# A change to a kernel

A Trainium2 kernel in Tile. Each change is traced through the code before it is run; then its result is given, and at the end why.

## The inputs

From the reference program:

~~~python
D_MODEL = 2048
BATCH = 1
SEQ = 256
DEPTH = 2
RMS_EPS = 1e-6
CONV_WIDTH = 4
LRU_WIDTH = D_MODEL
LRU_BLOCKS = 16
LRU_BLOCK = LRU_WIDTH // LRU_BLOCKS
LRU_C = 8.0
MLSTM_WIDTH = D_MODEL
MLSTM_HEADS = 8
MLSTM_HEAD_DIM = MLSTM_WIDTH // MLSTM_HEADS
MLSTM_QKV_BLOCK = 4
MLSTM_QKV_BLOCKS = MLSTM_WIDTH // MLSTM_QKV_BLOCK
MLSTM_CHUNK = 128
MLSTM_GN_EPS = 1e-6
EVEN_MIX = LRU_WIDTH + MLSTM_WIDTH
RWKV_WIDTH = 2 * D_MODEL
RWKV_HEAD_DIM = 64
RWKV_HEADS = RWKV_WIDTH // RWKV_HEAD_DIM
RWKV_DECAY_RANK = 96
RWKV_A_RANK = 96
RWKV_GN_EPS = 64e-5
kernel_name = 'hybrid_rglru_mlstm_rwkv7'
_first_inputs = setup_inputs
_narrow_inputs = setup_inputs
~~~

The reference program's inputs, by name, type and shape:

~~~text
x: float32 [1, 256, 2048]
l0_norm_pre: float32 [2048]
l0_w_in: float32 [2048, 8192]
l0_lru_conv_w: float32 [4, 2048]
l0_lru_conv_b: float32 [2048]
l0_lru_wa: float32 [16, 128, 128]
l0_lru_ba: float32 [2048]
l0_lru_wx: float32 [16, 128, 128]
l0_lru_bx: float32 [2048]
l0_lru_lambda: float32 [2048]
l0_m_conv_w: float32 [4, 2048]
l0_m_conv_b: float32 [2048]
l0_m_wq: float32 [512, 4, 4]
l0_m_wk: float32 [512, 4, 4]
l0_m_wv: float32 [512, 4, 4]
l0_m_wi: float32 [6144, 8]
l0_m_bi: float32 [8]
l0_m_wf: float32 [6144, 8]
l0_m_bf: float32 [8]
l0_m_skip: float32 [2048]
l0_m_gn: float32 [2048]
l0_w_out: float32 [4096, 2048]
l0_norm_post: float32 [2048]
l1_norm_pre: float32 [2048]
l1_w_in: float32 [2048, 16384]
l1_mu_rkv: float32 [12288]
l1_mu_w: float32 [2048]
l1_mu_a: float32 [2048]
l1_w0: float32 [4096]
l1_w1: float32 [2048, 96]
l1_w2: float32 [96, 4096]
l1_a0: float32 [4096]
l1_a1: float32 [2048, 96]
l1_a2: float32 [96, 4096]
l1_k_k: float32 [4096]
l1_k_a: float32 [4096]
l1_r_k: float32 [64, 64]
l1_gn_g: float32 [4096]
l1_gn_b: float32 [4096]
l1_w_out: float32 [4096, 2048]
l1_norm_post: float32 [2048]
~~~

## The kernel

This version passes the check below. Parts that the changes do not touch are left out, as marked.

~~~python
from contextlib import ExitStack
import concourse.bass as bass
import concourse.tile as tile
from concourse import mybir
from concourse._compat import with_exitstack
F32 = mybir.dt.float32
F32R = mybir.dt.float32r
AF = mybir.ActivationFunctionType
ALU = mybir.AluOpType
ADD, SUB, MUL, MAX, MIN = ALU.add, ALU.subtract, ALU.mult, ALU.max, ALU.min
P = 128
T = 256
D = 2048
KD = D // P
MIX = 2 * D
KM = MIX // P
EPS = 1e-6
GN0_EPS = 1e-6
GN1_EPS = 64e-5
# ... lines 20 to 28 left out
    at, out = 0, {}
# ... lines 30 to 32 left out
    return out, at
O0, NV0 = _offsets(V0)
O1, NV1 = _offsets(V1)
# ... lines 36 to 48 stand in the diff
    def add(self, gen, lane=0):
        if not self.lanes[lane]:
            self.ready[lane] = max(self.ready[lane], self.now)
        self.lanes[lane].append(gen)
        return gen
    def advance(self, i):
        try:
# ... lines 56 to 61 stand in the diff
        for i, q in enumerate(self.lanes):
            while q and self.ready[i] <= self.now:
                self.advance(i)
    def pending(self, gen):
        return any(gen in q for q in self.lanes)
# ... lines 67 to 72 stand in the diff
    def __init__(self, tc, eng):
        self.tc, self.eng, self.last = tc, eng, None
    def _chain(self, r):
        ins = getattr(r, "ins", r)
        if self.last is not None:
            self.tc.add_manual_dep(ins, self.last.name, mybir.DependencyInfo(
                mybir.DependencyClass.NoSync, mybir.DependencyReason.DATA), reason="order")
        self.last = ins
        return r
    def matmul(self, *a, **k):
        return self._chain(self.eng.matmul(*a, **k))
    def transpose(self, **k):
        return self._chain(self.eng.transpose(**k))
@with_exitstack
def two_layers(ctx, tc, x, gpost, cst, selc, v0, v1, w_in0, w_out0, w_in1, w_out1, lruw, qkvw,
               wif, gbias, lora1, lora2, out, dbg=None):
# ... lines 89 to 95 stand in the diff
    hp = ctx.enter_context(tc.tile_pool(name="hp", bufs=8))
    yp = ctx.enter_context(tc.tile_pool(name="yp", bufs=8))
    wp = ctx.enter_context(tc.tile_pool(name="wp", bufs=2))
    sp = ctx.enter_context(tc.tile_pool(name="small", bufs=2))
    pg = ctx.enter_context(tc.tile_pool(name="pg", bufs=4, space=PS))
    pm = ctx.enter_context(tc.tile_pool(name="pm", bufs=4, space=PS))
    dr = ctx.enter_context(tc.tile_pool(name="dr", bufs=1, space=bass.MemoryType.DRAM))
    def gbank():
        return pg.tile([P, 512], F32, name="gb", tag="gb")
# ... lines 105 to 113 stand in the diff
    x1d = dr.tile([4, P, 2, 512], F32, name="x1d")
    def activ(o, i, f, scale=1.0, bias=0.0, acc=None):
        if acc is None:
            act.activation(out=o, in_=i, func=f, scale=scale, bias=bias)
        else:
            act.activation(out=o, in_=i, func=f, scale=scale, bias=bias, accum_out=acc)
    vref = {}
    def vs0(name, i):
        return vref[0][:, O0[name][0] + i:O0[name][0] + i + 1]
    def va0(name):
        return vref[0][:, O0[name][0]:O0[name][0] + O0[name][1]]
    def split_w(raw, w=512):
        hi = wp.tile([P, 2, 512], F32R, name="whi", tag="whi", bufs=HI_BUFS)
        lo = wp.tile([P, 2, 512], F32R, name="wlo", tag="wlo", bufs=LO_BUFS)
        with tc.high_priority(offset=AHEAD):
            act.copy(hi[:, :, 0:w], raw[:, :, 0:w])
            dve.tensor_tensor(lo[:, :, 0:w], raw[:, :, 0:w], hi[:, :, 0:w].bitcast(F32), SUB)
        return hi, lo
    def load_w(src):
        raw = wp.tile([P, 2, 512], F32, name="raw", tag="raw", bufs=RAW_BUFS)
        nc.sync.dma_start(raw, src.rearrange("p (k f) -> p k f", k=2))
        return raw
    def in_mms(banks, hi, lo, pc, npieces, h, nft, rate):
        def mm(part, kk, f, hx, first=False, last=False):
            pe.matmul(banks[f // 2][:, (f % 2) * T:(f % 2 + 1) * T], lhsT=part[:, kk, f * P:(f + 1) * P], rhs=hx,
                      start=first, stop=last, skip_group_check=True)
        hs = [tuple(t[:, (2 * pc + kk) % 4, :] for t in h[(2 * pc + kk) // 4]) for kk in range(2)]
        for kk in range(2):
# ... lines 142 to 151 left out
    def in_proj(wsrc, h, rate):
        banks = [gbank(), gbank()]
        for pc in range(8):
            raw = load_w(wsrc[pc])
            hi, lo = split_w(raw)
            in_mms(banks, hi, lo, pc, 8, h, 4, rate)
        return banks
    def half(banks, f):
        return banks[f // 2][:, (f % 2) * T:(f % 2 + 1) * T]
    def split_y(src, yl):
        yh = hp.tile([P, 4, T], F32R, name="yh", tag="hp")
# ... lines 163 to 182 stand in the diff
            for pc in range(14):
                piece(c, pc, pair[c])
        wv_.drain()
        finish()
        for c in range(2):
            for pc in range(14, 16):
                piece(c, pc, pair[c])
# ... lines 190 to 218 stand in the diff
                    activ(hh[:, i, :], bf, AF.Copy, scale=g(4 * c + i))
                    dve.scalar_tensor_tensor(hl[:, i, :], bf, g(4 * c + i), hh[:, i, :].bitcast(F32), MUL, SUB)
            h.append((hh, hl))
        return h
    def conv(o, u, w, b):
        activ(o, u, AF.Identity, scale=w[3], bias=b)
# ... lines 225 to 238 left out
    def silu2(banks, sz):
        for b in range(2):
            bk = banks[b].rearrange("p (a t) -> p a t", a=2)
            s = sz[:, 2 * b:2 * b + 2, :]
# ... lines 243 to 286 stand in the diff
        gbs = c0.tile([8, 2], F32, name="gbs")
        nc.sync.dma_start(vec1, v1)
        d0 = c0.tile([P, 8, 16], F32, name="d0")
# ... lines 290 to 385 left out
        gt = c0.tile([8, 8, T], F32, name="gt")
        gf, gi, e, r1, r2, r3, aj, Mt = (gt[:, i, :] for i in range(8))
        aT = c0.tile([P, 4, 8], F32, name="aT")
        def gates():
            gs = s0.tile([40, T], F32, name="gs", tag="gs", bufs=1)
            act.copy(gs, gacc[64:104, :])
            dve.tensor_tensor(gs, gs, gacc[0:40, :], ADD)
            act.copy(gf, gs[32:40, :])
            dve.tensor_scalar(gf, gf, gbs[:, 1:2], None, ADD)
# ... lines 395 to 401 stand in the diff
            onesr = s0.tile([8, T], F32, name="onesr", tag="onesr", bufs=1)
            pool.memset(onesr, 1.0)
            dve.tensor_tensor_scan(r1, onesr, gf, 0.0, MUL, ADD)
# ... lines 405 to 411 stand in the diff
                    pe.transpose(out=b[:, (2 * i + tt) * 8:(2 * i + tt + 1) * 8], in_=src[:, tt * P:(tt + 1) * P], identity=ident[0:8, 0:8])
            dve.tensor_copy(aT[:, 0:2, :], b[:, 0:16].rearrange("p (a h) -> p a h", a=2))
            activ(aT[:, 2:4, :], b[:, 16:32].rearrange("p (a h) -> p a h", a=2), AF.Exp, scale=-1.0)
# ... lines 415 to 429 stand in the diff
            pe.matmul(nb[1][:, 0:257], lhsT=Dt[:, T:384], rhs=vtok[:, 1, hd, :], start=False, stop=True)
            st = s0.tile([P, 2, 6], F32, name="st", tag="st")
            mv = s0.tile([P, 2, 2], F32, name="mv", tag="mv")
# ... lines 433 to 454 left out
            for f in range(2):
                i = 2 * hd + f
                xm2 = xm2s[i // 4][:, i % 4, :]
                sk = s0.tile([P, T], F32, name="sk", tag="sk")
                activ(sk, xm2, AF.Copy, scale=hskip[:, i:i + 1])
                dve.scalar_tensor_tensor(xm2, b[:, f * T:(f + 1) * T], vs0("gn", i), sk, MUL, ADD)
# ... lines 461 to 467 stand in the diff
                b = mbank()
                pe.matmul(b[:, 0:T], lhsT=lwv[:, f, 0, :], rhs=yc[:, f, :], start=True, stop=True, skip_group_check=True)
                pe.matmul(b[:, T:2 * T], lhsT=lwv[:, f, 1, :], rhs=yc[:, f, :], start=False, stop=True, skip_group_check=True)
# ... lines 471 to 489 left out
        for c in range(4):
            banks = in_proj(w_in0[(8 + c) * 8:(9 + c) * 8], h, L0A / 10)
            wv_.drain(prev)
# ... lines 493 to 498 left out
        for c in range(4):
# ... lines 500 to 502 left out
            if c == 0:
                wv_.drain(prev)
# ... lines 505 to 511 left out
            banks = in_proj(w_in0[(4 + c) * 8:(5 + c) * 8], h, L0B / 10)
            wv_.drain(g1_)
# ... lines 514 to 518 left out
        for c in range(4):
            banks = in_proj(w_in0[(12 + c) * 8:(13 + c) * 8], h, L0B / 10)
            wv_.drain(heads[c])
            sz = t4("sz")
            silu2(banks, sz)
            ys = xm2s[c]
# ... lines 525 to 527 left out
            for i in range(8):
                nc.sync.dma_start(dbg["y0"][:, 4 * i:4 * i + 4, :], y0[i])
        def get_y(g):
# ... lines 531 to 550 stand in the diff
                nc.sync.dma_start(dbg["h1l"][:, 4 * c:4 * c + 4, :], h[c][1].bitcast(F32))
    with ExitStack() as l1:
        c1 = l1.enter_context(tc.tile_pool(name="c1", bufs=1))
        g1 = l1.enter_context(tc.tile_pool(name="g1", bufs=1))
# ... lines 555 to 557 left out
        def vs(name, i):
            return vec1[:, O1[name][0] + i:O1[name][0] + i + 1]
        def va(name):
            return vec1[:, O1[name][0]:O1[name][0] + O1[name][1]]
        def gt(name, tag, shape=(4, T), dt=F32, bufs=1):
            return g1.tile([P, *shape], dt, name=name, tag=tag, bufs=bufs)
        def t4(name, shape=(4, T), dt=F32, parts=P):
            return g1.tile([parts, *shape], dt, name=name, tag="t4", bufs=T1_BUFS)
# ... lines 566 to 578 left out
            dve.tensor_copy(zA[lo_], va("kk")[lo_])
            dve.tensor_copy(zB[hi_], va("kk")[hi_])
        tables()
        hid = c1.tile([96, 2, T], F32, name="hid")
        def loras():
            banks = [gbank(), gbank()]
            for pc in range(8):
                raw = wp.tile([P, 2, 512], F32, name="raw", tag="raw", bufs=RAW_BUFS)
# ... lines 587 to 593 left out
                hi, lo = split_w(wb, 384)
# ... lines 595 to 605 left out
        def shifted(banks, sec, g, o):
            for f in range(4):
                i = sec * 32 + 4 * g + f
                u = half(banks, f)
# ... lines 610 to 617 stand in the diff
            for f in range(4):
                i = 4 * g + f
                b = mbank()
# ... lines 621 to 625 left out
                yield 0.9
            dve.tensor_scalar(th, th, 1.0, None, ADD)
            for f in range(4):
# ... lines 629 to 639 stand in the diff
            for f in range(4):
                activ(sq[:, f, :], kt[:, f, :], AF.Square, scale=vs("kk", 4 * g + f))
            yield 2.4
            b = mbank()
            for f in range(4):
                for cp in range(2):
# ... lines 646 to 652 stand in the diff
                    dve.tensor_scalar(Gn[64 * hd:64 * hd + 64, :, par::2], bv[64 * par:64 * par + 64, :, :, hd], 1e-24, -2.0, MAX, MUL)
# ... lines 654 to 659 stand in the diff
            dve.tensor_tensor(kP, kt, iP, MUL)
            for f in range(4):
                i = 4 * g + f
                dve.scalar_tensor_tensor(AR[:, f, :, 0:64], c4(kt[:, f, :]), vs("kk", i), Pe[:, 4 * f:4 * f + 4, 0:64], MUL, MUL)
                for half_, s_, b_, z_ in ((0, sA, bA, zA), (1, sB, bB, zB)):
                    xx = g1.tile([P, T], F32, name="xx", tag="xx", bufs=3)
                    zz = g1.tile([P, T], F32, name="zz", tag="xx", bufs=3)
                    activ(xx, fa[:, f, :], AF.Identity, scale=col(s_, i), bias=col(b_, i))
                    activ(zz, kP[:, f, :], AF.Copy, scale=col(z_, i))
# ... lines 669 to 681 stand in the diff
                ab = [mbank(), mbank()]
                for c in range(4):
                    for hd in range(2):
                        hr = slice(64 * hd, 64 * hd + 64)
                        pe.matmul(ab[hd][:, 128 * c:128 * c + 128], lhsT=BK[hr, f, c, :], rhs=AR[hr, f, c, :],
                                  start=(c == 0), stop=True, skip_group_check=True)
                b = mbank()
                for c in range(4):
                    pe.transpose(out=b[:, c * P:(c + 1) * P], in_=BK[:, f, c, :], identity=ident)
# ... lines 691 to 709 stand in the diff
            pool.memset(Tf[:, 0:1024:33], 1.0)
            for q in range(2):
                qs = slice(32 * q, 32 * q + 32)
                dve.transpose(out=Ab[qs].rearrange("p i j -> p (i j)"), in_=Am[qs, 32 * q:32 * q + 32, :])
# ... lines 714 to 723 stand in the diff
                qs = slice(32 * q, 32 * q + 32)
                dve.transpose(out=TT[qs, :, 32 * q:32 * q + 32].rearrange("p m i -> p i m"), in_=Tb[qs])
                yield 1.2
# ... lines 727 to 732 stand in the diff
                zb = mbank()
                for m in ms:
                    pe.matmul(zb[32:64, 32 * (m % 16):32 * (m % 16) + 32], lhsT=Amm[0:32, m, 32:64], rhs=ZT[0:32, m, :],
                              start=(m % 16 == 0), stop=True, skip_group_check=True)
                act.copy(ZT[32:64, 16 * hf:16 * hf + 16, :], zb[32:64, :].rearrange("p (m c) -> p m c", m=16))
                yield 1.0
                tb = mbank()
                for m in ms:
                    pe.matmul(tb[0:32, 32 * (m % 16):32 * (m % 16) + 32], lhsT=ZT[32:64, m, :], rhs=TT[32:64, m, 32:64],
                              start=(m % 16 == 0), stop=True, skip_group_check=True)
                act.copy(TT[0:32, 16 * hf:16 * hf + 16, 32:64], tb[0:32, :].rearrange("p (m c) -> p m c", m=16))
                yield 1.0
            TTv = TT.rearrange("p (f h c) i -> p f h c i", f=4, h=2)
            act.copy(TTv[64:128, :, 0, :, :].rearrange("p f c i -> p f (c i)"), TTv[0:64, :, 1, :, :].rearrange("p f c i -> p f (c i)"))
# ... lines 747 to 770 stand in the diff
                    for hd in range(2):
                        os = slice(64 * (1 - hd), 64 * (1 - hd) + 64)
                        act.copy(UV[os, 2 * cp + ev, :, hd, :], bv[rs, :, hd, :])
# ... lines 774 to 788 stand in the diff
                for f in range(4):
                    for hd in range(2):
                        hr = slice(64 * hd, 64 * hd + 64)
                        kr = slice(0, P) if c else slice(64 * (1 - hd), 64 * (1 - hd) + 64)
# ... lines 793 to 798 left out
                for f in range(4):
                    for hd in range(2):
                        hr = slice(64 * hd, 64 * hd + 64)
                        pe.matmul(ub[hr, f * 64:(f + 1) * 64], lhsT=TTv[hr, f, 0, c, :], rhs=Ws[hr, f, :],
                                  start=(f == 0), stop=True, skip_group_check=True)
                for hd in range(2):
                    hr = slice(64 * hd, 64 * hd + 64)
# ... lines 806 to 808 left out
                Sp = St
                if c < 3:
                    sb = mbank()
                    for f in range(4):
                        for hd in range(2):
                            hr = slice(64 * hd, 64 * hd + 64)
# ... lines 815 to 823 left out
                        dve.tensor_tensor(Sn, sv, pcb, MUL)
                    for hd in range(2):
                        hr = slice(64 * hd, 64 * hd + 64)
# ... lines 827 to 920 stand in the diff
            for c in range(4):
                nc.sync.dma_start(xa[:, c, :, :], x1d[c])
                x1t[c] = xa[:, c, :, :]
        ogt = []
# ... lines 925 to 940 stand in the diff
        w.reshape(k // 256, 2, 128, n // 512, 512).transpose(3, 0, 2, 1, 4).reshape(-1, 128, 1024))
def _layout(np, a):
# ... lines 943 to 945 left out
    cst = np.zeros((128, NC), f)
# ... lines 947 to 954 left out
    sel = np.zeros((8, 8, 128), f)
# ... lines 956 to 975 left out
    gpost = np.stack([np.broadcast_to(a[n].reshape(4, 1, 512), (4, 128, 512)) for n in ("l0_norm_post", "l1_norm_post")])
# ... lines 977 to 983 left out
def kernel(**inputs):
# ... lines 985 to 992 left out
    for name, arr in zip(_NAMES, _layout(_np, a)):
        arr = _np.ascontiguousarray(arr)
        arrays[f"in_{name}_dram"] = arr
        args.append(nc.dram_tensor(f"in_{name}_dram", arr.shape, _mybir.dt.from_np(arr.dtype), kind="ExternalInput").ap())
    args.append(nc.dram_tensor("out_0_dram", (256, 2048), _mybir.dt.from_np(_np.dtype("float32")), kind="ExternalOutput").ap())
# ... lines 998 to 1002 left out
~~~

## The check

Each version is built for the chip and then run in the instruction-level simulator with its race detector on. The run must end, and the outputs must be finite and agree with the reference within bounds. A version can fail by a data race, a semaphore race, a deadlock, NaN or inf, wrong values, a read of memory that it has not written, or a refusal by the build. The simulator fills memory that was never written with NaN and refuses most reads of bytes that still belong to an earlier tile. Tile gives a tile its slot at its first write; tiles of one tag take their slots in the order in which the code first writes them, while other ready work may be reordered; a deadlock over slots is found when the kernel is built.

## Change 1, to the kernel above

~~~diff
--- before.py
+++ after.py
@@ -36,13 +36,15 @@
 C_ID, C_RM, C_RST, C_S2, C_BIG, C_BLK, C_BO = 0, 128, 256, 512, 514, 642, 674
 NC1, NC = 514, 802
 RAW_BUFS, HI_BUFS, LO_BUFS = 3, 2, 2
-T0_BUFS, T1_BUFS = 10, 4
+T0_BUFS, T1_BUFS = 9, 3
 AHEAD, RATE1 = 1000, 10
 RK, RR, RV, RZ, L0A, L0B = 10, 10, 10, 10, 10, 10
-PZ, PT, PY, PW, PU = 0, 0, 0, 0, 0
+PZ, IV = 10, 21
+DBG, NLAST = 0, 3
 ORDER = 1
 class Weave:
-    def __init__(self, lanes):
+    def __init__(self, tc, lanes):
+        self.tc = tc
         self.lanes = [[] for _ in range(lanes)]
         self.ready = [0.0] * lanes
         self.now = 0.0
@@ -56,6 +58,8 @@
             w = next(self.lanes[i][0])
             self.ready[i] = max(self.ready[i], self.now - 1.0) + (0.5 if w is None else w)
         except StopIteration:
+            if DBG:
+                print("end", self.lanes[i][0].__name__, round(self.now, 1))
             self.lanes[i].pop(0)
     def tick(self, dt):
         self.now += dt
@@ -67,6 +71,8 @@
     def drain(self, gen=None):
         while any(self.lanes) if gen is None else self.pending(gen):
             t = min(r for q, r in zip(self.lanes, self.ready) if q)
+            if DBG:
+                print("drain", gen.__name__ if gen else None, round(self.now, 1), [[x.__name__ for x in q] for q in self.lanes])
             self.now = max(self.now, t)
             self.tick(0.0)
 class InOrder:
@@ -89,7 +95,7 @@
     nc = tc.nc
     act, dve, pool, pe = nc.scalar, nc.vector, nc.gpsimd, nc.tensor
     PS = bass.MemoryType.PSUM
-    wv_ = Weave(3)
+    wv_ = Weave(tc, 3)
     if ORDER:
         pe = InOrder(tc, pe)
     base = ctx.enter_context(tc.tile_pool(name="base", bufs=1))
@@ -105,9 +111,9 @@
     def mbank():
         return pm.tile([P, 512], F32, name="mb", tag="mb")
     cs = base.tile([P, NC1], F32, name="cs")
-    nc.sync.dma_start(cs, cst[:, 0:NC1])
     ident = cs[:, C_ID:C_ID + 128]
-    bonesr = base.tile([P, P], F32R, name="bonesr")
+    bones = base.tile([P, P], F32, name="bones")
+    centre = base.tile([P, P], F32, name="centre")
     vec1 = base.tile([P, NV1], F32, name="vec1")
     mhalf = base.tile([P, 16], F32, name="mhalf")
     pool.memset(mhalf, -0.5)
@@ -163,20 +169,22 @@
         act.copy(yh, src)
         dve.tensor_tensor(yl, src, yh.bitcast(F32), SUB)
         return yh, yl
-    def out_proj(wsrc, get_y, evac, rate, finish):
+    def out_proj(wsrc, get_y, evac, rate, finish, after):
         ys = {}
-        def piece(c, pc, banks):
+        def mm(c, pc, hi, lo, part, kk, tt, bank):
+            k = 2 * pc + kk
+            pe.matmul(bank, lhsT=ys[k // 4][part % 2][:, k % 4, tt * P:(tt + 1) * P], rhs=(hi, hi, lo)[part][:, kk, :],
+                      start=(k == 0 and part == 0), stop=(k == KM - 1 and part == 2))
+        def weights(c, pc):
             if pc // 2 not in ys:
                 ys[pc // 2] = get_y(pc // 2)
-            raw = load_w(wsrc[c * 16 + pc])
-            hi, lo = split_w(raw)
+            return split_w(load_w(wsrc[c * 16 + pc]))
+        def piece(c, pc, banks):
+            hi, lo = weights(c, pc)
             for part in range(3):
                 for kk in range(2):
-                    k = 2 * pc + kk
-                    yy = ys[k // 4][part % 2][:, k % 4, :]
                     for tt in range(2):
-                        pe.matmul(banks[tt], lhsT=yy[:, tt * P:(tt + 1) * P], rhs=(hi, hi, lo)[part][:, kk, :],
-                                  start=(k == 0 and part == 0), stop=(k == KM - 1 and part == 2))
+                        mm(c, pc, hi, lo, part, kk, tt, banks[tt])
                     wv_.tick(0.44 * rate)
         pair = [[gbank(), gbank()] for _ in range(2)]
         for c in range(2):
@@ -190,29 +198,45 @@
             evac(c, pair[c])
         for c in range(2, 4):
             banks = [gbank(), gbank()]
-            for pc in range(16):
+            split = 16 - NLAST if c == 3 else 16
+            for pc in range(split):
                 piece(c, pc, banks)
-            evac(c, banks)
+            if c == 2:
+                evac(c, banks)
+                continue
+            last = [(pc, *weights(c, pc)) for pc in range(split, 16)]
+            for tt in range(2):
+                for pc, hi, lo in last:
+                    for part in range(3):
+                        for kk in range(2):
+                            mm(c, pc, hi, lo, part, kk, tt, banks[tt])
+                with tc.high_priority(offset=2 * AHEAD):
+                    evac(c, banks, (tt,))
+                    after(tt)
     def rstd(ss):
-        ms = sp.tile([P, 2], F32, name="ms", tag="ms")
+        ms = sp.tile([P, 1], F32, name="ms", tag="ms")
         dve.tensor_reduce(ms, ss, mybir.AxisListType.X, ADD)
         dve.tensor_scalar(ms, ms, 1.0 / D, EPS, MUL, ADD)
-        rs = sp.tile([P, 2], F32, name="rs", tag="rs")
-        pool.tensor_tensor(rs, ms, mhalf[:, 0:2], ALU.pow)
+        rs = sp.tile([P, 1], F32, name="rs", tag="rs")
+        pool.tensor_tensor(rs, ms, mhalf[:, 0:1], ALU.pow)
         return rs
-    def to_features(xs, rs, g):
+    def sums(n):
+        return [sp.tile([P, 4], F32, name=f"{n}{tt}", tag=f"{n}{tt}") for tt in range(2)]
+    def scale(ss):
+        d = sp.tile([P, P], F32, name="dg", tag="dg")
+        dve.tensor_scalar(d, ident, rstd(ss), None, MUL)
+        return d
+    def to_features(xs, dg, g):
         h = []
         for c in range(4):
-            for tt in range(2):
-                dve.tensor_scalar(xs[c][:, tt, :], xs[c][:, tt, :], rs[:, tt:tt + 1], None, MUL)
             hh = hp.tile([P, 4, T], F32R, name="hh", tag="hp")
             hl = hp.tile([P, 4, T], F32R, name="hl", tag="hp")
             for f2 in range(2):
                 b = mbank()
-                for f in range(2):
-                    for tt in range(2):
-                        pe.transpose(out=b[:, f * T + tt * P:f * T + (tt + 1) * P],
-                                     in_=xs[c][:, tt, (2 * f2 + f) * P:(2 * f2 + f + 1) * P], identity=ident)
+                for tt in range(2):
+                    for f in range(2):
+                        pe.matmul(b[:, f * T + tt * P:f * T + (tt + 1) * P], lhsT=xs[c][:, tt, (2 * f2 + f) * P:(2 * f2 + f + 1) * P],
+                                  rhs=dg[tt], start=(tt == 0 and f == 0), stop=True, skip_group_check=True)
                 for f in range(2):
                     i = 2 * f2 + f
                     bf = b[:, f * T:(f + 1) * T]
@@ -243,44 +267,47 @@
             activ(s, bk, AF.Tanh, scale=0.5)
             dve.scalar_tensor_tensor(s, s, 1.0, bk, ADD, MUL)
     def residual(layer, tile_of):
-        ss = sp.tile([P, 2, 4], F32, name="ss", tag="ss")
-        og = []
-        def evac(c, banks):
-            gp = tile_of("gp")
-            nc.sync.dma_start(gp[:, 0, :], gpost[layer, c])
-            o = tile_of("og")
-            sc = gp[:, 1, :]
-            for tt in range(2):
-                activ(sc, banks[tt], AF.Square, acc=ss[:, tt, c:c + 1])
-                dve.tensor_tensor(o[:, tt, :], banks[tt], gp[:, 0, :], MUL)
-            og.append(o)
+        ss = sums("sq")
+        og, gps = [], []
+        def evac(c, banks, tts=(0, 1)):
+            if len(og) == c:
+                gps.append(tile_of("gp"))
+                nc.sync.dma_start(gps[c][:, 0, :], gpost[layer, c])
+                og.append(tile_of("og"))
+            for tt in tts:
+                activ(gps[c][:, 1, :], banks[tt], AF.Square, acc=ss[tt][:, c:c + 1])
+                dve.tensor_tensor(og[c][:, tt, :], banks[tt], gps[c][:, 0, :], MUL)
         return ss, og, evac
     with ExitStack() as l0:
         c0 = l0.enter_context(tc.tile_pool(name="c0", bufs=1))
-        cs0 = c0.tile([P, NC - NC1], F32, name="cs0")
-        nc.sync.dma_start(cs0, cst[:, NC1:NC])
-        bigm = cs0[:, 0:128]
-        blk = cs0[:, 128:160]
-        act.copy(bonesr, cs0[:, 160:288])
-        vec0 = vref[0] = c0.tile([P, NV0], F32, name="vec0")
         tp = l0.enter_context(tc.tile_pool(name="t0", bufs=T0_BUFS))
         s0 = l0.enter_context(tc.tile_pool(name="s0", bufs=2))
         def t4(name):
             return tp.tile([P, 4, T], F32, name=name, tag="t4")
         def t5(name):
             return tp.tile([P, 2, 512], F32, name=name, tag="t4")
-        ss = sp.tile([P, 2, 4], F32, name="ss", tag="ss")
-        xs = []
-        for c in range(4):
-            xq = t5("xq")
-            nc.sync.dma_start(xq, x[:, c * 512:(c + 1) * 512].rearrange("(a p) d -> p a d", p=P))
-            xs.append(xq)
+        def load_x(name):
+            xs = []
+            for c in range(4):
+                xs.append(t5(name))
+                nc.sync.dma_start(xs[c], x[:, c * 512:(c + 1) * 512].rearrange("(a p) d -> p a d", p=P))
+            return xs
+        xs = load_x("xq")
+        nc.sync.dma_start(cs, cst[:, 0:NC1])
+        cs0 = c0.tile([P, NC - NC1], F32, name="cs0")
+        nc.sync.dma_start(cs0, cst[:, NC1:NC])
+        bigm = cs0[:, 0:128]
+        blk = cs0[:, 128:160]
+        act.copy(bones, cs0[:, 160:288])
+        dve.scalar_tensor_tensor(centre, bones, -1.0 / 64.0, ident, MUL, ADD)
+        vec0 = vref[0] = c0.tile([P, NV0], F32, name="vec0")
         nc.sync.dma_start(vec0, v0)
+        ss = sums("s0")
         for c in range(4):
             sq = t5("sq")
             for tt in range(2):
-                activ(sq[:, tt, :], xs[c][:, tt, :], AF.Square, acc=ss[:, tt, c:c + 1])
-        h = to_features(xs, rstd(ss), lambda i: vs0("pre", i))
+                activ(sq[:, tt, :], xs[c][:, tt, :], AF.Square, acc=ss[tt][:, c:c + 1])
+        h = to_features(xs, [scale(ss[tt]) for tt in range(2)], lambda i: vs0("pre", i))
         wiff = c0.tile([P, 48, 40], F32, name="wif")
         qkvs = c0.tile([P, 4, 16, 4], F32, name="qkvs")
         sel = c0.tile([8, 8, P], F32, name="sel")
@@ -395,7 +422,7 @@
             dve.tensor_scalar(r1, gf, -1.0, None, MUL)
             dve.tensor_tensor(e, gf, r1, MAX)
             activ(e, e, AF.Exp, scale=-1.0)
-            yield 1.5
+            yield 4.0
             lp = log1p_of(e, (r1, r2, r3))
             dve.scalar_tensor_tensor(gf, gf, 0.0, lp, MIN, SUB)
             yield 4.5
@@ -405,7 +432,7 @@
             dve.scalar_tensor_tensor(aj, gs[0:8, :], gbs[:, 0:1], r1, ADD, SUB)
             dve.tensor_tensor_scan(Mt, aj, aj, 0.0, MAX, MAX)
             dve.tensor_tensor(r2, r1, Mt, ADD)
-            yield 5.0
+            yield 7.0
             b = mbank()
             for i, src in enumerate((aj, r2)):
                 for tt in range(2):
@@ -415,15 +442,14 @@
             yield 1.2
         def head(hd):
             b = mbank()
-            pe.matmul(b[:, 0:T], lhsT=sel[:, hd, :], rhs=Mt, start=True, stop=False, skip_group_check=True)
-            pe.matmul(b[:, T:T + P], lhsT=sel[:, hd, :], rhs=Mt[:, P:T], start=False, stop=False, skip_group_check=True)
-            pe.matmul(b[:, 0:P], lhsT=ident, rhs=bigm, start=False, stop=False, skip_group_check=True)
-            pe.matmul(b[:, T:T + P], lhsT=ident, rhs=bigm, start=False, stop=True, skip_group_check=True)
+            pe.matmul(b[:, 0:T], lhsT=sel[:, hd, :], rhs=Mt, start=True, stop=True, skip_group_check=True)
             Dt = s0.tile([P, 384], F32, name="Dt", tag="Dt")
-            activ(Dt[:, 0:T], b[:, 0:T], AF.Exp, scale=-1.0, bias=aT[:, 0, hd:hd + 1])
-            activ(Dt[:, T:384], b[:, T:384], AF.Exp, scale=-1.0, bias=aT[:, 1, hd:hd + 1])
+            Dm = s0.tile([P, 2, P], F32, name="Dm", tag="Dm", bufs=1)
+            dve.tensor_tensor(Dm, b[:, 0:T].rearrange("p (a t) -> p a t", a=2), bigm.unsqueeze(1).broadcast_to([P, 2, P]), ADD)
+            for src, o, j in ((Dm[:, 0, :], 0, 0), (b[:, P:T], P, 0), (Dm[:, 1, :], T, 1)):
+                activ(Dt[:, o:o + P], src, AF.Exp, scale=-1.0, bias=aT[:, j, hd:hd + 1])
             dve.tensor_tensor(Dt, Dt, S[:, hd, :], MUL)
-            yield 2.5
+            yield 6.5
             nb = [mbank(), mbank()]
             pe.matmul(nb[0][:, 0:257], lhsT=Dt[:, 0:P], rhs=vtok[:, 0, hd, :], start=True, stop=True)
             pe.matmul(nb[1][:, 0:257], lhsT=Dt[:, P:T], rhs=vtok[:, 0, hd, :], start=True, stop=False)
@@ -461,7 +487,7 @@
             yield 1.2
         def lru(c, yc, lw, res):
             lwv = lw.rearrange("p a t -> p (a t)").rearrange("p (n g j) -> p n g j", n=4, g=2)
-            yield 2.5
+            yield 4.5
             thr, thi, a_, ts = t4("thr"), t4("thi"), t4("a_"), t4("ts")
             for f in range(4):
                 i = 4 * c + f
@@ -531,20 +557,16 @@
             yl = tp.tile([P, 4, T], F32R, name="yl0", tag="t4") if g == 0 else yp.tile([P, 4, T], F32R, name="yl", tag="yp")
             return split_y(y0[g], yl)
         ss, og, evac = residual(0, t5)
-        out_proj(w_out0, get_y, evac, 0, lambda: None)
-        xs = []
-        for c in range(4):
-            xq = t5("xr")
-            nc.sync.dma_start(xq, x[:, c * 512:(c + 1) * 512].rearrange("(a p) d -> p a d", p=P))
-            xs.append(xq)
-        rs = rstd(ss)
-        ss = sp.tile([P, 2, 4], F32, name="ss", tag="ss")
-        for c in range(4):
-            for tt in range(2):
-                dve.scalar_tensor_tensor(xs[c][:, tt, :], og[c][:, tt, :], rs[:, tt:tt + 1], xs[c][:, tt, :], MUL, ADD)
-                activ(og[c][:, tt, :], xs[c][:, tt, :], AF.Square, acc=ss[:, tt, c:c + 1])
-            nc.sync.dma_start(x1d[c], xs[c])
-        h = to_features(xs, rstd(ss), lambda i: vec1[:, O1["pre"][0] + i:O1["pre"][0] + i + 1])
+        ss1, xs, dg = sums("s1"), [], []
+        def after(tt):
+            rs = rstd(ss[tt])
+            for c in range(4):
+                dve.scalar_tensor_tensor(xs[c][:, tt, :], og[c][:, tt, :], rs, xs[c][:, tt, :], MUL, ADD)
+                activ(og[c][:, tt, :], xs[c][:, tt, :], AF.Square, acc=ss1[tt][:, c:c + 1])
+                nc.sync.dma_start(x1d[c, :, tt, :], xs[c][:, tt, :])
+            dg.append(scale(ss1[tt]))
+        out_proj(w_out0, get_y, evac, 0, lambda: xs.extend(load_x("xr")), after)
+        h = to_features(xs, dg, lambda i: vec1[:, O1["pre"][0] + i:O1["pre"][0] + i + 1])
         if dbg is not None and "h1" in dbg:
             for c in range(4):
                 nc.sync.dma_start(dbg["h1"][:, 4 * c:4 * c + 4, :], h[c][0].bitcast(F32))
@@ -610,8 +632,13 @@
                 activ(o[:, f, :], u, AF.Copy, scale=col(omu, i))
                 dve.scalar_tensor_tensor(o[:, f, 1:T], u[:, 0:T - 1], vs("mu", i), o[:, f, 1:T], MUL, ADD)
         c4 = lambda t: t.rearrange("p (c t) -> p c t", t=64)
+        def until(gen):
+            while wv_.pending(gen):
+                yield 0.44
         def prep(g, st):
             kt = st["k"]
+            if g == 0:
+                yield 4.0
             l2 = wp.tile([P, 2, 512], F32, name="raw", tag="raw", bufs=RAW_BUFS)[0:96]
             nc.sync.dma_start(l2, lora2[:, g, :, :])
             th, fa = t4("th"), t4("fa")
@@ -629,11 +656,11 @@
                 dve.tensor_tensor_scan(th[:, f, :], rst, th[:, f, :], 0.0, MUL, ADD)
             yield 3.2
             Pe = gt("Pe", "Pe", (16, 65))
-            iP = gt("iP", "iP")
+            iP = t4("iP")
             pool.memset(Pe[:, :, 0:1], 1.0)
             activ(Pe[:, :, 1:65], th.rearrange("p f t -> p (f t)").rearrange("p (c t) -> p c t", t=64), AF.Exp, scale=-0.5 * C_DEC)
             activ(iP, th, AF.Exp, scale=0.5 * C_DEC)
-            PC = gt("PC", "PC", (4, 4))
+            PC = gt("PC", "PC", (4, 4), bufs=2)
             dve.tensor_copy(PC, Pe[:, :, 64:65].rearrange("p (f c) o -> p f (c o)", f=4))
             yield 2.2
             sq = t4("sq")
@@ -646,7 +673,7 @@
                     n = (2 * f + cp) * 2
                     pe.matmul(b[:, n:n + 2], lhsT=sq[:, f, cp * P:(cp + 1) * P], rhs=sel2,
                               start=(n == 0), stop=True, skip_group_check=True)
-            Gn = gt("Gn", "Gn", (4, 4))
+            Gn = gt("Gn", "Gn", (4, 4), bufs=2)
             bv = b[:, 0:16].rearrange("p (f c h) -> p f c h", f=4, c=2)
             for par in range(2):
                 for hd in range(2):
@@ -654,6 +681,8 @@
             Gf = Gn.rearrange("p a b -> p (a b)")
             dve.reciprocal(Gf, Gf)
             yield 1.0
+            if g:
+                yield from until(val[g - 1])
             AR = gt("AR", "AR", (4, 4, 128))
             BK = gt("BK", "b8", (4, 4, 128))
             kP = t4("kP")
@@ -669,13 +698,36 @@
                     dve.tensor_tensor(BK[:, f, :, 64 * half_:64 * half_ + 64], c4(xx), c4(zz), MUL)
                     yield 0.6
             st.update(Pe=Pe, PC=PC, Gn=Gn, AR=AR, BK=BK)
+        def blocks(g, st):
+            AR, BK, Gn = st["AR"], st["BK"], st["Gn"]
+            yield 3.5
+            Aab = g1.tile([64, 4, 2, 4, 64], F32, name="Aab", tag="c8")
+            for f2 in range(2):
+                b = mbank()
+                for f in range(2):
+                    for c in range(4):
+                        for hd in range(2):
+                            hr = slice(64 * hd, 64 * hd + 64)
+                            n = (f * 4 + c) * 64
+                            pe.matmul(b[hr, n:n + 64], lhsT=BK[hr, 2 * f2 + f, c, 64 * hd:64 * hd + 64], rhs=AR[hr, 2 * f2 + f, c, 0:64],
+                                      start=(n == 0), stop=True, skip_group_check=True)
+                yield 0.5
+                for hd in range(2):
+                    hr = slice(64 * hd, 64 * hd + 64)
+                    dve.tensor_tensor(Aab[:, 2 * f2:2 * f2 + 2, hd, :, :], b[hr].rearrange("p (f c i) -> p f c i", f=2, c=4),
+                                      Gn[hr, 2 * f2:2 * f2 + 2, :].unsqueeze(3).broadcast_to([64, 2, 4, 64]), MUL)
+                    yield 0.9
+            st["Aab"] = Aab
         def scores(g, st):
-            rt, AR, BK, Pe, Gn = st["r"], st["AR"], st["BK"], st["Pe"], st["Gn"]
+            rt, AR, BK, Pe = st["r"], st["AR"], st["BK"], st["Pe"]
+            yield 1.0
             for f in range(4):
                 dve.tensor_tensor(AR[:, f, :, 64:128], c4(rt[:, f, :]), Pe[:, 4 * f:4 * f + 4, 1:65], MUL)
                 yield 0.5
+            yield 1.0
+            Rc = gt("Rc", "Rc", (4, 4, 64))
+            act.copy(Rc, AR[:, :, :, 64:128])
             At = gt("At", "At", (4, 2, 4, 128))
-            Aab = g1.tile([64, 4, 2, 4, 64], F32, name="Aab", tag="c8")
             BKt = gt("BKt", "BKt", (4, 4, 128))
             rm4 = rmask.unsqueeze(1).broadcast_to([P, 4, 128])
             for f in range(4):
@@ -691,19 +743,18 @@
                 yield 0.2
                 for hd in range(2):
                     v = ab[hd].rearrange("p (c j) -> p c j", c=4)
-                    hr = slice(64 * hd, 64 * hd + 64)
-                    dve.tensor_tensor(Aab[:, f, hd, :, :], v[hr, :, 0:64], Gn[hr, f, :].unsqueeze(2).broadcast_to([64, 4, 64]), MUL)
                     dve.tensor_tensor(At[:, f, hd, :, :], v, rm4, MUL)
-                    yield 1.0
+                    yield 0.9
                 act.copy(BKt[:, f, :, :], b.rearrange("p (c j) -> p c j", c=4))
             for hd in range(2):
                 hr = slice(64 * hd, 64 * hd + 64)
                 act.copy(At[hr, :, hd, :, 0:64], AR[hr, :, :, 0:64])
                 yield 0.5
-            st.update(At=At, Aab=Aab, BKt=BKt)
+            st.update(At=At, BKt=BKt, Rc=Rc)
         def inverse(g, st):
             Aab = st["Aab"]
-            Ab, Tb, tm = t4("Ab", (32, 32), parts=64), t4("Tb", (32, 32), parts=64), t4("tm", (31, 32), parts=64)
+            Ab, Tb = t4("Ab", (32, 32), parts=64), t4("Tb", (32, 32), parts=64)
+            tf = g1.tile([64, T], F32, name="tf", tag="xx", bufs=3)
             Am = Aab.rearrange("p f h c i -> p i (f h c)")
             Tf = Tb.rearrange("p i c -> p (i c)")
             pool.memset(Tf, 0.0)
@@ -714,10 +765,12 @@
                 yield 1.2
             for j in range(31):
                 n, w = 31 - j, j + 1
-                dve.tensor_tensor(tm[:, 0:n, 0:w], Ab[:, j + 1:32, j:j + 1].broadcast_to([64, n, w]),
-                                  Tb[:, j:j + 1, 0:w].broadcast_to([64, n, w]), MUL)
-                dve.tensor_tensor(Tb[:, j + 1:32, 0:w], Tb[:, j + 1:32, 0:w], tm[:, 0:n, 0:w], ADD)
-                yield 0.36 + 2 * n * w / 960.0
+                tm = tf[:, 0:n * w].rearrange("p (i c) -> p i c", c=w)
+                dve.tensor_tensor(tm, Ab[:, j + 1:32, j:j + 1].broadcast_to([64, n, w]), Tb[:, j:j + 1, 0:w].broadcast_to([64, n, w]), MUL)
+                dve.tensor_tensor(Tb[:, j + 1:32, 0:w], Tb[:, j + 1:32, 0:w], tm, ADD)
+                yield (0.36 + 2 * n * w / 960.0) * IV / 10
+            if g:
+                yield from until(rec[g - 1])
             TT = gt("TT", "TT", (32, 64))
             pool.memset(TT[32:64, :, 0:32], 0.0)
             for q in range(2):
@@ -727,6 +780,7 @@
             ZT = t4("ZT", (32, 32), parts=64)
             dve.transpose(out=ZT[0:32].rearrange("p m c -> p c m"), in_=Tb[0:32].rearrange("p i c -> p c i"))
             yield 1.8
+            yield PZ / 10
             Amm = Aab.rearrange("p f h c i -> p (f h c) i")
             for hf in range(2):
                 ms = range(16 * hf, 16 * hf + 16)
@@ -747,24 +801,21 @@
             yield 0.5
             st["T"] = TTv
         def values(g, st):
-            AR, BK, vt = st["AR"], st["BK"], st["v"]
-            bi = t4("bi")
-            for f in range(4):
-                i = 4 * g + f
-                for hd in range(2):
-                    hr = slice(64 * hd, 64 * hd + 64)
-                    dve.scalar_tensor_tensor(c4(bi[hr, f, :]), AR[hr, f, :, 64:128], vs("rk", i)[hr],
-                                             BK[hr, f, :, 64 * (1 - hd):64 * (1 - hd) + 64], MUL, MUL)
-                yield 0.8
-            bh, bl = t4("bh", dt=F32R), t4("bl", dt=F32R)
-            act.copy(bh, bi)
-            dve.tensor_tensor(bl, bi, bh.bitcast(F32), SUB)
-            yield 2.2
-            UV = gt("UV", "b8", (4, 4, 2, 64))
+            Rc, BK, vt = st["Rc"], st["BK"], st["v"]
+            bi = gt("bi", "kr")
+            for hd in range(2):
+                hr = slice(64 * hd, 64 * hd + 64)
+                dve.tensor_tensor(bi[hr].rearrange("p f (c t) -> p (f c) t", t=64), Rc[hr].rearrange("p f c t -> p (f c) t"),
+                                  BK[hr, :, :, 64 * (1 - hd):64 * (1 - hd) + 64].rearrange("p f c t -> p (f c) t"), MUL)
+                yield 1.9
+            for f in range(4):
+                activ(bi[:, f, :], bi[:, f, :], AF.Copy, scale=vs("rk", 4 * g + f))
+            yield 1.0
+            UV = gt("UV", "UV", (4, 4, 2, 64))
             for cp in range(2):
                 b = mbank()
                 for f in range(4):
-                    pe.transpose(out=b[:, f * P:(f + 1) * P], in_=vt[:, f, cp * P:(cp + 1) * P], identity=ident)
+                    pe.matmul(b[:, f * P:(f + 1) * P], lhsT=vt[:, f, cp * P:(cp + 1) * P], rhs=centre, start=(f == 0), stop=True, skip_group_check=True)
                 bv = b.rearrange("p (f h v) -> p f h v", f=4, h=2)
                 for ev in range(2):
                     rs = slice(64 * ev, 64 * ev + 64)
@@ -774,15 +825,17 @@
                 yield 1.2
             for f2 in range(2):
                 b = mbank()
-                for n, t in enumerate((bh, bl)):
-                    pe.matmul(b, lhsT=bonesr, rhs=t[:, 2 * f2:2 * f2 + 2, :].rearrange("p a t -> p (a t)"), start=(n == 0), stop=(n == 1))
+                pe.matmul(b, lhsT=bones, rhs=bi[:, 2 * f2:2 * f2 + 2, :].rearrange("p a t -> p (a t)"), start=True, stop=True)
                 v2 = vt[:, 2 * f2:2 * f2 + 2, :]
                 dve.tensor_tensor(v2, v2, b.rearrange("p (a t) -> p a t", a=2), MUL)
                 yield 0.8
             st["UV"] = UV
         def recur(g, st):
-            At, BKt, UV, AR, Gn, PC, TTv = (st[n] for n in ("At", "BKt", "UV", "AR", "Gn", "PC", "T"))
-            Yb = [mbank(), mbank()]
+            yield from until(st["inv"])
+            At, BKt, UV, Rc, Gn, PC, TTv = (st[n] for n in ("At", "BKt", "UV", "Rc", "Gn", "PC", "T"))
+            vt = st["v"]
+            Yn = gt("Yn", "Yn", (2, 4, 2, 64))
+            Yb = None
             St = None
             for c in range(4):
                 wb = mbank()
@@ -827,94 +880,97 @@
                         act.copy(UV[hr, c + 1, :, hd, :], Sn[hr])
                     St = Sn
                     yield 2.4
+                if c % 2 == 0:
+                    Yb = [mbank(), mbank()]
+                cr = [slice(64 * ((c + hd) % 2), 64 * ((c + hd) % 2) + 64) for hd in range(2)]
                 for f in range(4):
                     for hd in range(2):
-                        o = Yb[hd][64 * (c % 2):64 * (c % 2) + 64, (c // 2) * 256 + f * 64:(c // 2) * 256 + (f + 1) * 64]
-                        pe.matmul(o, lhsT=At[:, f, hd, c, 64:128], rhs=UV[:, c, f, hd, :], start=(c < 2 and f == 0),
+                        pe.matmul(Yb[hd][cr[hd], f * 64:(f + 1) * 64], lhsT=At[:, f, hd, c, 64:128],
+                                  rhs=UV[:, c, f, hd, :], start=(f == 0),
                                   stop=(c == 0), skip_group_check=True)
                 yield 0.2
                 if c:
                     for f in range(4):
                         for hd in range(2):
                             hr = slice(64 * hd, 64 * hd + 64)
-                            o = Yb[hd][64 * (c % 2):64 * (c % 2) + 64, (c // 2) * 256 + f * 64:(c // 2) * 256 + (f + 1) * 64]
-                            pe.matmul(o, lhsT=AR[hr, f, c, 64:128], rhs=Sp[hr, f, :], start=False, stop=True, skip_group_check=True)
+                            pe.matmul(Yb[hd][cr[hd], f * 64:(f + 1) * 64], lhsT=Rc[hr, f, c, :],
+                                      rhs=Sp[hr, f, :], start=False, stop=True, skip_group_check=True)
                     yield 0.2
-            Yn = gt("Yn", "c8", (2, 4, 2, 64))
-            yo, vr = [], []
-            for hd in range(2):
-                yv = Yb[hd].rearrange("p (n v) -> p n v", v=64)
-                mn = sp.tile([P, 8], F32, name="mn", tag="mn")
-                dve.tensor_reduce(mn, yv, mybir.AxisListType.X, ADD)
-                dve.tensor_scalar(mn, mn, 1.0 / 64.0, None, MUL)
-                yo.append(Yn[:, :, :, hd, :].rearrange("p a f v -> p (a f) v"))
-                dve.tensor_tensor(yo[hd], yv, mn.unsqueeze(2).broadcast_to([P, 8, 64]), SUB)
-                yield 1.5
-            for hd in range(2):
-                yq = t4("yq", (8, 64))
-                activ(yq, yo[hd], AF.Square)
-                vr.append(sp.tile([P, 8], F32, name="vr", tag="vr"))
-                dve.tensor_reduce(vr[hd], yq, mybir.AxisListType.X, ADD)
-                dve.tensor_scalar(vr[hd], vr[hd], 1.0 / 64.0, GN1_EPS, MUL, ADD)
-                pool.tensor_tensor(vr[hd], vr[hd], mhalf[:, 0:8], ALU.pow)
-                yield 1.0
-            for hd in range(2):
-                dve.tensor_tensor(yo[hd], yo[hd], vr[hd].unsqueeze(2).broadcast_to([P, 8, 64]), MUL)
-            yield 2.0
-            yT = t4("yT")
-            vt = st["v"]
-            for f2 in range(2):
+                if c == 1:
+                    nm = wv_.add(norm(0, Yb, Yn, Yn[:, 1]), 2)
+            yT = gt("yT", "Rc", (2, 4, P))
+            yield from until(nm)
+            yield from norm(1, Yb, Yn, yT[:, 1].rearrange("p f (h v) -> p f h v", h=2))
+            for cc in range(2):
                 b = mbank()
-                for f in range(2):
-                    for cp in range(2):
-                        pe.transpose(out=b[:, f * T + cp * P:f * T + (cp + 1) * P],
-                                     in_=Yn[:, cp, 2 * f2 + f, :, :].rearrange("p h v -> p (h v)"), identity=ident)
-                for f in range(2):
-                    i = 4 * g + 2 * f2 + f
-                    activ(yT[:, 2 * f2 + f, :], b[:, f * T:(f + 1) * T], AF.Identity, scale=vs("gg", i), bias=vs("gb", i))
-                yield 0.7
-            dve.tensor_tensor(yT, yT, vt, ADD)
+                for f in range(4):
+                    pe.transpose(out=b[:, f * P:(f + 1) * P], in_=Yn[:, cc, f, :, :].rearrange("p h v -> p (h v)"), identity=ident)
+                for f in range(4):
+                    activ(yT[:, cc, f, :], b[:, f * P:(f + 1) * P], AF.Identity, scale=vs("gg", 4 * g + f), bias=vs("gb", 4 * g + f))
+                dve.tensor_tensor(yT[:, cc], yT[:, cc], vt[:, :, cc * P:(cc + 1) * P], ADD)
+                yield 1.3
             st["y"] = yT
-            yield 1.2
-        y1 = {}
+        def norm(cc, Yb, Yn, yq):
+            yo = Yn[:, cc].rearrange("p f h v -> p (f h) v")
+            yb = [b[:, 0:256].rearrange("p (f v) -> p f v", v=64) for b in Yb]
+            act.copy(Yn[:, cc, :, 0, :], yb[0])
+            for i, o in ((slice(64, 128), slice(0, 64)), (slice(0, 64), slice(64, 128))):
+                act.copy(Yn[o, cc, :, 1, :], yb[1][i])
+            yq = yq.rearrange("p f h v -> p (f h) v")
+            activ(yq, yo, AF.Square)
+            yield 1.8
+            vr = sp.tile([P, 8], F32, name="vr", tag="vr")
+            dve.tensor_reduce(vr, yq, mybir.AxisListType.X, ADD)
+            dve.tensor_scalar(vr, vr, 1.0 / 64.0, GN1_EPS, MUL, ADD)
+            pool.tensor_tensor(vr, vr, mhalf[:, 0:8], ALU.pow)
+            yield 1.8
+            dve.tensor_tensor(yo, yo, vr.unsqueeze(2).broadcast_to([P, 8, 64]), MUL)
+            yield 1.5
+        y1, rec, val, ys_ = {}, {}, {}, {}
         def final(g, st):
             zt = st["z"]
             if g < NG - 1:
                 y = yp.tile([P, 4, T], F32, name="y", tag="yp")
             else:
                 y = zt
-            dve.scalar_tensor_tensor(y, st["y"], 0.5, zt, MUL, MUL)
-            y1[g] = y
+            for cc in range(2):
+                ts = slice(cc * P, (cc + 1) * P)
+                dve.scalar_tensor_tensor(y[:, :, ts], st["y"][:, cc], 0.5, zt[:, :, ts], MUL, MUL)
+            ys_[g] = y
             yield 1.2
-        pr = None
         for g in range(NG):
             st = {}
             banks = in_proj(w_in1[(8 + g) * 8:(9 + g) * 8], h, RK / 10)
+            if g:
+                wv_.drain(val[g - 1])
             st["k"] = gt("kt", "kr")
             shifted(banks, 1, g, st["k"])
             if g == 0:
                 loras()
             pp = wv_.add(prep(g, st))
-            banks = in_proj(w_in1[(16 + g) * 8:(17 + g) * 8], h, RV / 10)
-            if pr is not None:
-                wv_.drain(pr)
-            st["v"] = gt("vt", "vt")
-            shifted(banks, 2, g, st["v"])
+            wv_.add(blocks(g, st))
+            st["inv"] = wv_.add(inverse(g, st))
             banks = in_proj(w_in1[g * 8:(g + 1) * 8], h, RR / 10)
             wv_.drain(pp)
             st["r"] = gt("rt", "kr")
             shifted(banks, 0, g, st["r"])
-            for part in (scores, values, inverse, recur):
-                pr = wv_.add(part(g, st))
+            wv_.add(scores(g, st), 1)
             banks = in_proj(w_in1[(24 + g) * 8:(25 + g) * 8], h, RZ / 10)
+            if g:
+                wv_.drain(y1[g - 1])
             st["z"] = gt("zt", "zt")
             silu2(banks, st["z"])
-            wv_.add(final(g, st))
+            banks = in_proj(w_in1[(16 + g) * 8:(17 + g) * 8], h, RV / 10)
+            st["v"] = gt("vt", "vt")
+            shifted(banks, 2, g, st["v"])
+            val[g] = wv_.add(values(g, st), 1)
+            rec[g] = wv_.add(recur(g, st), 1)
+            y1[g] = wv_.add(final(g, st), 1)
         def get_y(g):
             if g == NG - 1:
                 wv_.drain()
             yl = yp.tile([P, 4, T], F32R, name="yl", tag="yp")
-            return split_y(y1[g], yl)
+            return split_y(ys_[g], yl)
         x1t = {}
         def finish():
             xa = gt("xa", "At", (4, 2, 512))
@@ -925,16 +981,19 @@
         def tile_of(name):
             if name == "gp":
                 return gt("gp", "kr", (2, 512))
-            ogt.append(t4("og", (2, 512)))
-            return ogt[-1]
+            if not ogt:
+                for tag in ("AR", "b8"):
+                    pair = gt("og", tag, (2, 2, 512))
+                    ogt.extend([pair[:, 0], pair[:, 1]])
+            return ogt.pop(0) if len(ogt) > 1 else ogt[0]
         ss, og, evac = residual(1, tile_of)
-        out_proj(w_out1, get_y, evac, RATE1 / 10, finish)
-        rs = rstd(ss)
-        for c in range(4):
-            for tt in range(2):
+        def after(tt):
+            rs = rstd(ss[tt])
+            for c in range(4):
                 xo = x1t[c][:, tt, :]
-                dve.scalar_tensor_tensor(xo, og[c][:, tt, :], rs[:, tt:tt + 1], xo, MUL, ADD)
+                dve.scalar_tensor_tensor(xo, og[c][:, tt, :], rs, xo, MUL, ADD)
                 nc.sync.dma_start(out[tt * P:(tt + 1) * P, c * 512:(c + 1) * 512], xo)
+        out_proj(w_out1, get_y, evac, RATE1 / 10, finish, after)
 def _pack_w(np, w):
     k, n = w.shape
     return np.ascontiguousarray(
~~~

### Trace

1. The hunks, in order.
- Constants: `T0_BUFS` 10→9, `T1_BUFS` 4→3, `NLAST = 3` new. `RAW_BUFS, HI_BUFS, LO_BUFS = 3, 2, 2` is unchanged context.
- `Weave` takes `tc`; debug prints sit behind `DBG` = 0.
- Base tiles: `bonesr` is replaced by `bones` and `centre`; the `cs` load moves later.
- `out_proj`: `weights`, `mm` and `after` are new; the last 3 pieces of c=3 run tt by tt (tags `raw`, `whi`, `wlo`).
- `rstd`, `sums`, `scale`, `to_features`: the row scale becomes a matmul with a diagonal `dg`.
- `residual`: `evac` takes `tts`; `gps` and `og` are lists.
- Layer 0 start: loads reordered; `gates`, `head` and `lru` change yields and the mask add.
- Layer 0 end: `xr` is loaded in `finish`; `after(tt)` does the residual.
- Layer 1: `prep`, `blocks`, `scores`, `inverse`, `values`, `recur`, `norm`, `final`; tags `t4`, `kr`, `b8`, `Rc`, `UV`, `Yn`, `xx`.
- Layer 1 end: `og` uses tags `AR` and `b8`; `after` stores the output.

2. Base tiles. Is `centre` read before it is written? `act.copy(bones, cs0[:, 160:288])` follows the `cs0` load, and `dve.scalar_tensor_tensor(centre, bones, -1.0 / 64.0, ident, MUL, ADD)` follows the `cs` load. The reader is `values` in layer 1. `mhalf` is still written by memset. Closed.

3. `to_features`. Per bank there are four matmuls into columns `f*T + tt*P`, with `start` only at tt=0, f=0. The Trainium skill's PSUM page says that `first_mm` clears the bank's bits, and later matmuls overwrite where bits are clear. The four ranges of 128 are disjoint, so each overwrites. With `dg` diagonal, `lhsT.T @ dg` is the transpose with each token scaled by its rstd, which is the right value.

4. `head`. `b[:, 0:T]` holds the selected row. `Dm[:,0]` adds `bigm` to columns 0:128 and `Dm[:,1]` to 128:256; the middle exponent reads `b[:, P:T]` unmasked with `j` = 0. That yields the same three blocks as the removed matmuls. The DVE add has one PSUM input and one SBUF input, which is legal.

5. Layer 0 tag `t4` with 9 slots at the out projection, in first-write order: `yl0`, four `xr`, then `gp`/`og` pairs. At c=2 the live tiles are `yl0` 1, `xr` 4, `og` 3, `gp` 1: 9. At c=3, `og` is the fourth. `yl0` is last read by `piece(3, 0)` and `piece(3, 1)`, traced before `evac(3)`, so its slot returns: 4 + 4 + 1 = 9. It fits. Occupancy during the LRU phase rests on left-out lines.

6. Layer 1 tag `t4` with 3 slots. The visible `prep` order is `th`, `fa`, `iP`, `sq`, `kP`. `th` ends at the exponent that writes `iP`; `sq` takes its slot and ends at the `sel2` matmuls; `kP` follows while `fa` and `iP` live. `inverse` holds `Ab`, `Tb`, `ZT`: 3. Both are on lane 0, so they follow one another. `tf` holds T = 256 floats; the largest `n*w` is at j=15, 16*16 = 256. Fits.

7. `recur` and `norm` with four `mb` banks. Do the second pair of `Yb` banks precede the readers of the first? `norm(0, ...)` joins lane 2 after c=1. In c=2, before `Yb` is drawn again, lane 1 meets `yield 1.4`, and `max(ready, now - 1.0) + 1.4` exceeds `now`, so lane 2 runs in that tick and traces its copies out of both banks. The list passed is not altered by rebinding `Yb`. Closed.

8. Can the `until` waits circle? `prep(g)` on lane 0 waits for `val[g-1]` on lane 1; `recur(g-1)` waits for `inv` of g-1, earlier on lane 0; `inverse(g)` waits for `rec[g-1]`. Each wait points to earlier work, so tracing ends.

9. Last part of `out_proj`, c=3. `split = 16 - NLAST` = 13. Then `last = [(pc, *weights(c, pc)) for pc in range(split, 16)]` calls `split_w` for pc = 13, 14, 15 before any matmul of these pieces. Each call draws `whi` with `bufs=HI_BUFS` and `wlo` with `bufs=LO_BUFS`, both 2. `raw` has 3 slots and is freed by the split, so it is not a limit.
Question: does piece 15 get a `whi` slot?
- whi(13) takes the slot freed by piece 11, and whi(14) that of piece 12; those pieces' matmuls stand earlier, so both are granted.
- whi(15) is first written by `act.copy(hi[:, :, 0:w], raw[:, :, 0:w])` and needs the slot of whi(13), or that of whi(14).

10. When is whi(13) released? After all its readers. The loop is `for tt in range(2): for pc, hi, lo in last:`. Issued order: tt=0 with pc 13, 14, 15 (6 matmuls each, 18), then `evac` and `after(0)`, then tt=1 with pc 13, 14, 15. The last readers of whi(13) and whi(14) are both in tt=1, as `part` 0 and 1 read `hi`; `part` 2 reads `lo`, so `wlo` has the same shape.
Could tt=1, pc 13 go ahead of tt=0, pc 15? `ORDER = 1` wraps `pe` in `InOrder`, whose `_chain` adds a dependency from each PE instruction to the one before. So tt=1, pc 13 follows tt=0, pc 15, which reads whi(15), whose write needs the slot of whi(13). The cycle is: copy into whi(15) → release of whi(13) → tt=1 matmul of pc 13 → tt=0 matmul of pc 15 → copy into whi(15).

11. Does anything break this cycle? `tc.high_priority(offset=AHEAD)` alters only priority. No printed line alters `HI_BUFS` after the constants, and the `bufs` argument is given at the tile itself. In layer 0 this already occurs at its own `out_proj`, c=3, whatever the schedule. For comparison, `piece` uses each pair within its own six steps for both tt, so two slots suffice there.

12. Remaining places, briefly. `tile_of` in layer 1 pops 3 of 4 views and returns the fourth, never empty. `AR` and `b8` pairs are 2*2*512 = 2048 floats, equal to the tiles they follow. The hidden LRU lines stay undecided.

13. Weighing: steps 9 to 11 give a certain cycle over slots, three live weight pairs for two slots with an ordered PE. It is met when the kernel is built, before any value or race could appear. The forecast is a deadlock.

Verdict before the run: it deadlocks (chance of passing: 3 in 100).

### Result

The version deadlocked.

~~~text
DeadlockException: Deadlock detected!
Tile whi_6417 (needed by I-6419, InstTensorCopy from kernel.py::135) is waiting for a slot of tag 'whi' (without tag= or offset=, a tile's tag is its name) of pool 'wp' (bufs=2); all of that tag's slots are held by whi_6405, whi_6411.
Tile raw_6675 (needed by I-6676, InstDMACopy from kernel.py::140) is waiting for a slot of tag 'raw' (without tag= or offset=, a tile's tag is its name) of pool 'wp' (bufs=3); all of that tag's slots are held by raw_6415, raw_6615, raw_6645.
If the tiles on a line above must be live at the same time, raise bufs= for their tag or give some of them another tag.
  line 1057, in kernel: with _tile.TileContext(nc) as tc:
~~~

## Trying a fix

Steps 9 to 11 found it: whi_6417 is piece 15's, while whi_6405 and whi_6411, pieces 13 and 14, hold both slots. Raw_6415 feeds that blocked split; the raw line follows. Two pieces per token-half tail fit both layers' two slots without more SBUF.

~~~diff
--- before.py
+++ after.py
@@ -41,5 +41,5 @@
 RK, RR, RV, RZ, L0A, L0B = 10, 10, 10, 10, 10, 10
 PZ, IV = 10, 21
-DBG, NLAST = 0, 3
+DBG, NLAST = 0, 2
 ORDER = 1
 class Weave:
~~~

Piece 13 now finishes both token halves before the tail. The weights of pieces 14 and 15 take the slots of pieces 12 and 13, whose readers all stand earlier, so the cycle is gone in both layers, for whi and wlo alike. Sums and bank flags keep their order, and no tile is added. The remaining risk is a hidden second fault: slots of t4 in the left-out LRU lines, or a race or value error in the rewritten layer 1. Chance of passing: 77 in 100.

The patched version passed the check.

The run confirms that two held pieces fit two slots, in the check; the patched version was not run on a chip. The patch cures the fault and adds no order. It gives up the order by token half for piece 13 only. Layer 1 calls the same `out_proj`, so no other place needs mending. The pass also answers the forecast's worry about a second fault hidden behind the first, as far as the check reaches.

## Why change 1 failed

The rule that decides the case is that an SBUF tag can hold at most `bufs` live tiles, and a slot returns only after the last use of its tile, which for these weights is a read. It comes from the code and the message. Before the change, `piece` split one pair of weights and used it for both token halves before the next split, so its last readers never stood behind a later piece's matmuls.

On a chip. The build stops while the instructions are being ordered, so no program exists and nothing reaches a chip.

The trace in hindsight. The forecast was right, and steps 9 to 11 decided it. Step 7 holds: `norm` is due at once when it is added, and lane 1 goes on into c=2 and, at `yield 2.4` at the latest, yields with its ready time past `now`, so the same pass over the lanes reaches lane 2 before the c=2 `Yb` draw. Step 9's statement that `raw` is not a limit holds as to the cause; the message's raw line is a consequence. The `t4` count of step 5 left the LRU phase to left-out lines; the patched version leaves those lines alone and passed.

To carry over. When a change loads several tiles of one tag ahead of a loop that revisits all of them in a second pass, compare the number held with that tag's `bufs`. Where the order of the two passes is fixed, as `InOrder` fixes it here, none is released before the second pass.
